# A change to a kernel

A Trainium2 kernel in Tile. Each change is traced through the code before it is run; then its result is given, and at the end why.

## The inputs

From the reference program:

~~~python
D_MODEL = 1024
BATCH = 1
SEQ = 128
DEPTH = 2
DEC_BATCH = 1
DEC_SEQ = 512
PAST_LEN = 128
GRID_W = 64
HEAD_DIM = 64
N_EVEN = (DEPTH + 1) // 2
N_ODD = DEPTH // 2
H_A = 8
Q_RANK = 256
KV_RANK = 128
NOPE_A = 64
ROPE_A = 32
V_A = 64
QK_A = NOPE_A + ROPE_A
H_B = 8
NA_ROWS = 8
NA_COLS = 16
H_C = 8
KV_C = 2
H_D = 8
KV_D = 2
SWA_HALF = 128
QBLOCK = 128
ROPE_THETA = 10000.0
EPS = 1e-6
NEG_INF = -1e30
EVEN_SPLITS = (Q_RANK, KV_RANK, ROPE_A, H_A * V_A, H_B * HEAD_DIM, H_B * HEAD_DIM, H_B * HEAD_DIM, H_B * HEAD_DIM)
EVEN_IN = sum(EVEN_SPLITS)
EVEN_MIX = H_A * V_A + H_B * HEAD_DIM
ODD_SPLITS = (H_C * HEAD_DIM, KV_C * HEAD_DIM, KV_C * HEAD_DIM, H_C * HEAD_DIM, H_D * HEAD_DIM, KV_D * HEAD_DIM, KV_D * HEAD_DIM, H_D * HEAD_DIM)
ODD_IN = sum(ODD_SPLITS)
ODD_MIX = H_C * HEAD_DIM + H_D * HEAD_DIM
kernel_name = 'hybrid_diffusion_prefix_trunk_step'
~~~

The reference program's inputs, by name, type and shape:

~~~text
x_prompt: float32 [1, 128, 1024]
x_sample: float32 [1, 512, 1024]
cache_mla_ckv: float32 [1, 1, 128, 128]
cache_mla_krope: float32 [1, 1, 128, 32]
cache_na_k: float32 [1, 1, 8, 128, 64]
cache_na_v: float32 [1, 1, 8, 128, 64]
cache_gqa_k: float32 [1, 1, 2, 128, 64]
cache_gqa_v: float32 [1, 1, 2, 128, 64]
cache_swa_k: float32 [1, 1, 2, 128, 64]
cache_swa_v: float32 [1, 1, 2, 128, 64]
c: float32 [1, 1024]
c_ctx: float32 [1024]
norm_g: float32 [2, 1024]
w_mod: float32 [2, 1024, 3072]
b_mod: float32 [2, 3072]
w_in_even: float32 [1, 1024, 2976]
mla_qa_g: float32 [1, 256]
w_q_up: float32 [1, 256, 768]
mla_kva_g: float32 [1, 128]
w_kv_up: float32 [1, 128, 1024]
mla_q_g: float32 [1, 96]
mla_k_g: float32 [1, 96]
na_q_g: float32 [1, 64]
na_k_g: float32 [1, 64]
na_rpb: float32 [1, 8, 15, 31]
w_out_even: float32 [1, 1024, 1024]
w_in_odd: float32 [1, 1024, 2560]
gqa_q_g: float32 [1, 64]
gqa_k_g: float32 [1, 64]
swa_q_g: float32 [1, 64]
swa_k_g: float32 [1, 64]
swa_sink: float32 [1, 8]
w_out_odd: float32 [1, 1024, 1024]
~~~

## The kernel

This version passes the check below. Parts that the changes do not touch are left out, as marked.

~~~python
from contextlib import ExitStack
import numpy as np
import concourse.bass as bass
import concourse.tile as tile
from concourse import mybir
from concourse._compat import with_exitstack
F32 = mybir.dt.float32
F32R = mybir.dt.float32r
AF = mybir.ActivationFunctionType
OP = mybir.AluOpType
AX = mybir.AxisListType
PSUM = bass.MemoryType.PSUM
DRAM = bass.MemoryType.DRAM
D = 1024
EPS = 1e-6
# ... lines 16 to 23 left out
NW, NRAW = 9, 4
# ... lines 25 to 28 left out
def trunk_kernel(ctx: ExitStack, tc: tile.TileContext, a: dict):
    nc = tc.nc
    V, S, G, T = nc.vector, nc.scalar, nc.gpsimd, nc.tensor
    dma = nc.sync.dma_start
    def pool(name, side="left", bufs=1, space=None):
        kw = dict(name=name, bufs=bufs, reuse_waits="tile")
        if space is not None:
            kw["space"] = space
        else:
            kw["side"] = side
        return tc.alloc_tile_pool(**kw)
    psum = pool("psum", space=PSUM)
    def ps_s():
        return psum.tile([128, 2, 512], F32, tag="S", name="ps_s", bufs=2)
    def ps_t():
        return psum.tile([128, 512], F32, tag="T", name="ps_t", bufs=4)
    def f32(ap):
        return ap.bitcast(F32)
    const = pool("const")
    wp = pool("wp")
# ... lines 49 to 58 left out
    dma(out=cT, in_=a["cT"])
    dma(out=cols, in_=a["cols"])
    dma(out=ident, in_=a["ident"])
    V.memset(sc, 0.0)
    ce = const.tile([128, 8, 2], F32, name="ce")
    S.activation(out=ce, in_=cT, func=AF.Exp, scale=-1.0)
    V.tensor_scalar(out=ce, in0=ce, scalar1=1.0, scalar2=None, op0=OP.add)
    V.reciprocal(out=ce, in_=ce)
    V.tensor_tensor(out=sc[:, :, 0:2], in0=cT, in1=ce, op=OP.mult)
    for l in range(2):
        V.tensor_scalar(out=bs1[:, 8 * l:8 * l + 8], in0=cols[:, C_B + 24 * l + 8:C_B + 24 * l + 16],
                        scalar1=1.0, scalar2=None, op0=OP.add)
    V.tensor_scalar(out=gcol[:, 0:1], in0=cols[:, C_NAQ:C_NAQ + 1], scalar1=-(64 ** -0.5), scalar2=None, op0=OP.mult)
    V.tensor_scalar(out=gcol[:, 1:2], in0=cols[:, C_NAK:C_NAK + 1], scalar1=1.0, scalar2=None, op0=OP.mult)
    V.tensor_scalar(out=gcol[:, 2:3], in0=cols[:, C_MQ:C_MQ + 1], scalar1=-(96 ** -0.5), scalar2=None, op0=OP.mult)
    V.tensor_scalar(out=gcol[:, 3:4], in0=cols[:, C_MK:C_MK + 1], scalar1=1.0, scalar2=None, op0=OP.mult)
    epsc = const.tile([128, 1], F32, name="epsc")
    V.memset(epsc, EPS)
    def rstd(p, ss, n, d, nm, bias=None):
        w = p.tile([128, n], F32, tag="rw" + nm, name="rw", bufs=2)
        y = p.tile([128, n], F32, tag="ry" + nm, name="ry", bufs=2)
        t = p.tile([128, n], F32, tag="rt" + nm, name="rt", bufs=2)
        S.activation(out=y, in_=ss, func=AF.Ln, scale=1.0 / d, bias=epsc if bias is None else bias)
        if bias is None:
            V.tensor_scalar(out=w, in0=ss, scalar1=-0.5 / d, scalar2=-0.5 * EPS, op0=OP.mult, op1=OP.add)
        else:
            V.tensor_scalar(out=w, in0=ss, scalar1=1.0 / d, scalar2=bias, op0=OP.mult, op1=OP.add)
            V.tensor_scalar(out=w, in0=w, scalar1=-0.5, scalar2=None, op0=OP.mult)
        hold["act"] = S.activation(out=y, in_=y, func=AF.Exp, scale=-0.5).ins
        if n == 1:
            V.scalar_tensor_tensor(out=t, in0=y, scalar=y, in1=w, op0=OP.mult, op1=OP.mult)
        else:
            V.tensor_tensor(out=t, in0=y, in1=y, op=OP.mult)
            V.tensor_tensor(out=t, in0=t, in1=w, op=OP.mult)
        V.scalar_tensor_tensor(out=y, in0=t, scalar=1.5, in1=y, op0=OP.add, op1=OP.mult)
        return y
    def seg(src, off, n, nseg=1, stride=0):
        X = src.shape[1]
# ... lines 97 to 121 left out
    st = {"load": 0, "conv": 0}
    def load_raw():
# ... lines 124 to 129 left out
        if NRAW <= i < 8:
            t = yBt.rearrange("p a n -> p (a n)")[:, 512 * (i - NRAW):512 * (i - NRAW) + 512]
        else:
            t = wp.tile([128, 512], F32, tag="raw", name="raw", bufs=NRAW)
        hold["raw"] = dma(out=t[:, 0:ns * n].rearrange("p (s n) -> p s n", s=ns), in_=f(k)).ins
        raws[i] = t
    hold = {}
    def split_w(dst_hi, dst_lo, src, i):
        S.activation(out=dst_hi, in_=src, func=AF.Copy)
        (V if i % 2 else G).tensor_tensor(out=dst_lo, in0=src, in1=f32(dst_hi), op=OP.subtract)
    def after(key, f):
        with tc.issue_after(hold[key]):
            f()
    wextra = []
    def wtile():
# ... lines 145 to 150 left out
        return wp.tile([128, 2, 512], F32R, tag="W", name="W", bufs=NW)
    def conv(odd=None):
        i = st["conv"]
        if i >= len(pieces):
            return
        st["conv"] += 1
        c, k = pieces[i]
        _, ns, n = chunks[c]
        w = ns * n
        t = wtile()
        r = raws.pop(i)
        split_w(t[:, 0, 0:w], t[:, 1, 0:w], r[:, 0:w], i if odd is None else odd)
        W[c, k] = t
        if i < 4:
            after("raw", load_raw)
        elif i >= 8:
            load_raw()
    PASS = ((0, 0), (0, 1), (1, 0))
    def wmod_load(p, l, c0s, n, bufs):
        t = p.tile([128, 8, len(c0s) * n], F32, tag="wm", name="wm", bufs=bufs)
        src = a["w_mod"]
        for i, c0 in enumerate(c0s):
            hold["wm"] = dma(out=t[:, :, i * n:(i + 1) * n],
                in_=bass.AP(tensor=src.tensor, offset=src.offset + l * D * 3 * D + c0,
                            ap=[[3 * D, 128], [128 * 3 * D, 8], [1, n]])).ins
# ... lines 176 to 181 left out
        S.activation(out=out, in_=ps[:, 0:n], func=AF.Copy)
    def mod_cols(p, ms, ps):
# ... lines 184 to 186 left out
        V.tensor_reduce(out=mc, in_=ps[:, 0:256].rearrange("p (u g v) -> p u v g", u=2, g=4)[:, :, 0:2], axis=AX.X, op=OP.add)
        return mc
    def mod_T(l, j, p, ms, ps):
        mc = mod_cols(p, ms, ps)
        V.tensor_scalar(out=modS[:, l, j, :], in0=mc[:, 0], scalar1=bs1[:, 8 * l + j:8 * l + j + 1],
                        scalar2=cols[:, C_G + 8 * l + j:C_G + 8 * l + j + 1], op0=OP.add, op1=OP.mult)
        V.tensor_scalar(out=modB[:, l, j, :], in0=mc[:, 1], scalar1=cols[:, C_B + 24 * l + j:C_B + 24 * l + j + 1],
                        scalar2=None, op0=OP.add)
    def mod_G(l, i, p, ms, ps):
        mc = mod_cols(p, ms, ps)
        for u in range(2):
            j = 2 * i + u
            V.tensor_scalar(out=modG[:, l, j, :], in0=mc[:, u],
                            scalar1=cols[:, C_B + 24 * l + 16 + j:C_B + 24 * l + 17 + j], scalar2=None, op0=OP.add)
    def gate_rows(l, p, which, tag=None):
        gb = p.tile([128, 1024], F32, tag=tag or "gb%d" % which, name="gb%d" % which, bufs=1)
        for h in range(2):
            ps = ps_t()
            for i in range(4):
                T.transpose(ps[:, 128 * i:128 * i + 128], modG[:, l, 4 * h + i, which:which + 1].to_broadcast([128, 128]),
# ... lines 207 to 209 left out
    def xrow(x, t, perm):
        if t == 4:
            return a["x_prompt"]
        src = a["x_sample"]
        if perm:
            return bass.AP(tensor=src.tensor, offset=src.offset + 16 * t * D, ap=[[D, 16], [64 * D, 8], [1, D]])
        return src[128 * t:128 * t + 128, :]
    def norm_rows(p, x):
        j = yBt.rearrange("p a n -> p (a n)")[:, 1536:2560]
        ss = p.tile([128, 1], F32, tag="nss", name="nss", bufs=2)
        S.activation(out=j, in_=x, func=AF.Square, accum_out=ss)
        r = rstd(p, ss, 1, D, "n")
        V.tensor_scalar(out=x, in0=x, scalar1=r, scalar2=None, op0=OP.mult)
    def h_evac(hT, l, j, n0, n, ps, p, v, mix=False):
        sc_, sh_ = modS[:, l, j, v:v + 1], modB[:, l, j, v:v + 1]
        hi, lo = hT[:, j, 0, n0:n0 + n], hT[:, j, 1, n0:n0 + n]
        hold["h"] = S.activation(out=hi, in_=ps, func=AF.Identity, scale=sc_, bias=sh_).ins
# ... lines 227 to 229 left out
        else:
            V.tensor_scalar(out=t, in0=ps, scalar1=sc_, scalar2=sh_, op0=OP.mult, op1=OP.add)
        (V if mix and j % 2 or l == 0 and j == 7 else G).tensor_tensor(out=lo, in0=t, in1=f32(hi), op=OP.subtract)
    def tok_units(hT, t, c, c0, c1, post, last):
        box = {}
        def unit(k0):
            def f():
                if k0 == 0:
                    box["ps"] = ps_t()
                ps = box["ps"]
# ... lines 240 to 243 left out
                if last:
                    conv()
                    conv()
# ... lines 247 to 250 left out
    def gate_units(hT, c, c0, dst, p, last, bufs=2):
        box = {}
        def unit(hf, k0):
            def f():
                if hf == 0 and k0 == 0:
                    box["g"] = dst()
                if k0 == 0:
                    box["ps"] = ps_t()
                ps, g = box["ps"], box["g"]
# ... lines 260 to 264 left out
                if last and hf == 1:
                    conv()
                    conv()
# ... lines 268 to 276 left out
    filler = []
    credit = [0.0]
    rest = [0]
    def fill(ns):
        credit[0] += ns
        while len(filler) > rest[0] and credit[0] > 0:
            c, f = filler.pop(0)
# ... lines 284 to 289 left out
    def emit(units):
        for _, f in units:
# ... lines 292 to 299 left out
    def softmax_fin(P, den, n, w):
        V.reciprocal(out=den, in_=den)
        G.tensor_tensor(out=P, in0=P, in1=den[:, :, None].to_broadcast([128, n, w]), op=OP.mult)
# ... lines 303 to 309 left out
    def band_pair(p, Q, KH, KL, Vt, nb, sink, y, g, perm, budget, mid=None, late=False, pre=None):
# ... lines 311 to 314 left out
        def scores(j):
# ... lines 316 to 329 left out
            if sink is not None and j < 4:
                n = w + 1
                G.tensor_copy(out=P[:, :, w:n], in_=sink[2][:, :, None])
            den = p.tile([128, 2], F32, tag="den", name="den", bufs=4)
            if j < 4:
                n0 = BANDS[j][3]
                for e in range(2):
                    V.tensor_tensor_reduce(out=P[:, e, 0:w], in0=s[:, e, 0:w], in1=nb[e][:, n0:n0 + w], scale=1.0,
                                           scalar=3e38 if sink is None else sink[e][1], op0=OP.add, op1=OP.min,
                                           accum_out=m[:, e:e + 1])
                src = P
            else:
                V.tensor_reduce(out=m, in_=s[:, :, 0:w], axis=AX.X, op=OP.min)
# ... lines 343 to 346 left out
            for e in range(2):
                S.activation(out=P[:, e, 0:n], in_=src[:, e, 0:n], func=AF.Exp, scale=-1.0, bias=m[:, e:e + 1],
                             accum_out=den[:, e:e + 1])
            if sink is not None and j == 4:
# ... lines 351 to 353 left out
                V.tensor_tensor(out=den, in0=den, in1=es, op=OP.add)
            if j < 4 and late:
                V.reciprocal(out=den, in_=den)
                G.tensor_copy(out=rden[:, j].rearrange("p (e d) -> p e d", e=2), in_=den[:, :, None].to_broadcast([128, 2, 64]))
# ... lines 358 to 363 left out
            else:
                G.tensor_tensor(out=P[:, :, 0:w], in0=P[:, :, 0:w], in1=den[:, :, None].to_broadcast([128, 2, w]),
# ... lines 366 to 393 left out
        def out():
            o = ps_t()
            parts = (("c", 0, 2, 0), ("c", 11, 2, 256), (0, 1, 2, 0), (1, 2, 3, 0), (2, 6, 3, 128), (3, 10, 2, 256))
            for i, (kc, i0, nj, q0) in enumerate(parts):
                for e in range(2):
                    T.matmul(o[64 * e:64 * e + 64, q0:q0 + 128 * nj], lhsT=Vt(kc, e),
                             rhs=PT[e][:, i0:i0 + 3 * (nj - 1) + 1:3, :], start=(i == 0), stop=(i == len(parts) - 1),
# ... lines 401 to 427 left out
    class Full:
        def __init__(self, p, npair, prep, score, Vt, y, gates, g0, perm, budget, tail=None):
            self.__dict__.update(locals())
            self.P, self.PT, self.Pp = {}, {}, {}
        def gate(self, i):
            return self.gates[self.g0 + i]
        def s_step(self, h, t):
# ... lines 435 to 440 left out
            V.tensor_reduce(out=m, in_=s[:, :, 0:320], axis=AX.XY, op=OP.min)
            S.activation(out=P.rearrange("p (u n) -> p u n", u=2), in_=s[:, :, 0:320], func=AF.Exp, scale=-1.0, bias=m,
                         accum_out=den)
# ... lines 444 to 446 left out
        def p_step(self, i):
# ... lines 448 to 454 left out
            V.tensor_reduce(out=m, in_=s[:, :, 0:128], axis=AX.X, op=OP.min)
            for e in range(2):
                S.activation(out=P[:, e, :], in_=s[:, e, 0:128], func=AF.Exp, scale=-1.0, bias=m[:, e:e + 1],
                             accum_out=den[:, e:e + 1])
# ... lines 459 to 523 left out
    def hi_lo(p, hi, lo, src, gain=None):
# ... lines 525 to 535 left out
    def lo_of(out, src, hi, gain=None):
# ... lines 537 to 546 left out
    def k_dup(K, e, dst, src, gain=None):
# ... lines 548 to 555 left out
    y0 = pool("y0", side="right")
# ... lines 557 to 559 left out
    yAt = y0.tile([128, 4, 640], F32, name="yAt")
    yBt = yBp.tile([128, 4, 640], F32, name="yBt")
    upraw = yAt.rearrange("p a n -> p (a n)")
    yA = [yAt[:, i, :] for i in range(4)]
    yB = [yBt[:, i, :] for i in range(4)]
# ... lines 565 to 577 left out
    for t in range(5):
        x = sp.tile([128, 1024], F32, name="x%d" % t)
        dma(out=x, in_=xrow(None, t, False))
# ... lines 581 to 613 left out
        src = ps.rearrange("p (i n) -> p i n", i=4)
# ... lines 615 to 625 left out
    def start_mod(q, ms):
# ... lines 627 to 630 left out
        V.tensor_reduce(out=mc, in_=pc.rearrange("p (u g v) -> p u v g", u=4, g=4)[:, :, 0:2], axis=AX.X, op=OP.add)
        for i in range(2):
            j = 2 * q + i
            V.tensor_scalar(out=modS[:, 0, j, :], in0=mc[:, i], scalar1=bs1[:, j:j + 1],
                            scalar2=cols[:, C_G + j:C_G + j + 1], op0=OP.add, op1=OP.mult)
            V.tensor_scalar(out=modB[:, 0, j, :], in0=mc[:, 2 + i], scalar1=cols[:, C_B + j:C_B + j + 1],
                            scalar2=None, op0=OP.add)
# ... lines 638 to 652 left out
    def start_hs(q, ms):
        start_mod(q, ms)
        for j in (2 * q, 2 * q + 1):
            start_h(j)
            after("h", conv)
# ... lines 658 to 666 left out
    for _ in range(NW - 8):
        conv()
# ... lines 669 to 677 left out
    for e in range(2):
        G.memset(f32(KLB[e])[64 - 64 * e:128 - 64 * e, :], 0.0)
    def brow(t, r0, n):
        dma(out=t, in_=bass.AP(tensor=rows.tensor, offset=rows.offset + r0, ap=[[0, 128], [1, n]]))
    for e in range(2):
        for h0 in (0, 64):
            dma(out=naK[h0:h0 + 64, e], in_=a["nakT"][64 * e:64 * e + 64])
    dma(out=naV, in_=a["nav"])
    dma(out=maskB, in_=a["maskB"])
# ... lines 687 to 691 left out
    def b_cache(p):
        kn = bp.tile([128, 128], F32, tag="kn", name="kn", bufs=1)
        hold["kn"] = G.tensor_tensor(out=kn, in0=qk[p][:, 4, 128:256], in1=nakrow, op=OP.mult).ins
        dma(out=a["new_na_k"][2 * p:2 * p + 2].rearrange("h t d -> t h d"),
            in_=kn.rearrange("t (h d) -> t h d", h=2))
        hold["nav"] = dma(out=a["new_na_v"][2 * p:2 * p + 2].rearrange("h t d -> t h d"),
                          in_=vv[p][:, 4, :].rearrange("t (h d) -> t h d", h=2)).ins
    def b_post(p):
        def f(t, ps):
# ... lines 701 to 703 left out
            sq = bp.tile([128, 256], F32, tag="sq", name="sq", bufs=2)
            S.activation(out=sq, in_=q, func=AF.Square)
            ss = bp.tile([128, 4], F32, tag="ss", name="ss", bufs=2)
            V.tensor_reduce(out=ss, in_=sq.rearrange("p (h d) -> p h d", h=4), axis=AX.X, op=OP.add)
            r = rstd(bp, ss, 4, 64, "b")
            qv = q.rearrange("p (h d) -> p h d", h=4)
            G.tensor_tensor(out=qv, in0=qv, in1=r[:, :, None].to_broadcast([128, 4, 64]), op=OP.mult)
# ... lines 711 to 739 left out
    def b_bias(p):
        nb = []
        for e in range(2):
            r = bp.tile([128, 384], F32, tag="rpb", name="rpb", bufs=2)
            dma(out=r, in_=a["rpbT"][2 * p + e])
            t = bp.tile([128, 1152], F32, tag="nb", name="nb", bufs=2)
            G.memset(t[:, 256:384], 0.0)
            G.memset(t[:, 768:896], 0.0)
            G.tensor_tensor(out=t[:, 0:256], in0=maskB[:, 0:256], in1=r[:, 0:256], op=OP.subtract)
            G.tensor_tensor(out=t[:, 384:768], in0=maskB[:, 256:640], in1=r, op=OP.subtract)
            G.tensor_tensor(out=t[:, 896:1152], in0=maskB[:, 640:896], in1=r[:, 128:384], op=OP.subtract)
# ... lines 751 to 753 left out
    kr = e0p.tile([128, 6, 32], F32, name="kr")
    lats = {}
    def e0_post(t, ps):
        j = bp.tile([128, 256], F32, tag="sq", name="sq", bufs=2)
        ss = e0p.tile([128, 2], F32, tag="ess2", name="ess2", bufs=2)
        S.activation(out=j, in_=ps[:, 0:256], func=AF.Square, scale=1.0 / 16, accum_out=ss[:, 0:1])
        S.activation(out=j[:, 0:128], in_=ps[:, 256:384], func=AF.Square, scale=128 ** -0.5, accum_out=ss[:, 1:2])
        S.activation(out=kr[:, t, :], in_=ps[:, 384:416], func=AF.Copy)
        r = rstd(e0p, ss, 2, 1, "l")
        l = e0p.tile([128, 384], F32, tag="lat", name="lat", bufs=5)
        V.scalar_tensor_tensor(out=l[:, 0:256], in0=ps[:, 0:256], scalar=r[:, 0:1], in1=erow[:, 0:256],
                               op0=OP.mult, op1=OP.mult)
        V.scalar_tensor_tensor(out=l[:, 256:384], in0=ps[:, 256:384], scalar=r[:, 1:2], in1=erow[:, 256:384],
                               op0=OP.mult, op1=OP.mult)
        if t == 4:
            dma(out=a["new_mla_ckv"], in_=l[:, 256:384])
            dma(out=a["new_mla_krope"], in_=kr[:, 4, :])
# ... lines 771 to 775 left out
    for z, t0, n in groups:
        S.activation(out=sq0[:, t0:t0 + n], in_=z[:, :, 0:256], func=AF.Square)
        V.tensor_reduce(out=ss0[:, 4 * t0:4 * (t0 + n)], in_=sq0[:, t0:t0 + n].rearrange("p t (h d) -> p (t h) d", d=64),
                        axis=AX.X, op=OP.add)
    for z, t0, n in groups:
        S.activation(out=vv[0][:, t0:t0 + n], in_=z[:, :, 256:384], func=AF.Copy)
    r0 = rstd(bp, ss0, 20, 64, "b0")
    hold0 = hold["act"]
    for z, t0, n in groups:
        holdn = V.tensor_tensor(out=qk[0][:, t0:t0 + n].rearrange("p t (h d) -> p t h d", d=64),
                        in0=z[:, :, 0:256].rearrange("p t (h d) -> p t h d", d=64),
                        in1=r0[:, 4 * t0:4 * (t0 + n)].rearrange("p (t h) -> p t h", h=4)[:, :, :, None].to_broadcast([128, n, 4, 64]),
                        op=OP.mult).ins
    b_cache(0)
    with tc.issue_after(hold["nav"]):
        brow(erow, R_QA, 384)
        dma(out=kr[:, 5, :], in_=a["krope_c"])
        dma(out=upraw[:, 0:1024], in_=a["w_kv_up"])
        for k in range(2):
            dma(out=upraw[:, 1024 + 768 * k:1792 + 768 * k], in_=a["w_q_up"][128 * k:128 * k + 128, :])
    for p in range(4):
        if p == 0:
            u = gate_units(hT, "BP%d" % p, 384, new_gB, bp, True)
            with tc.issue_after(holdn):
                emit(u[:-4])
            with tc.issue_after(hold0), tc.issue_after(holdn):
                emit(u[-4:])
        if p == 0:
            with tc.issue_after(hold["kn"]):
# ... lines 805 to 810 left out
        if p < 3:
            b_new(p + 1)
            for t in range(5):
                filler.extend(tok_units(hT, t, "BP%d" % (p + 1), 0, 384, b_post(p + 1), False))
        else:
            for t in range(5):
                filler.extend(tok_units(hT, t, "E0", 0, 416, e0_post, t == 4))
# ... lines 818 to 822 left out
        drain()
    bp.release()
    ga = pool("ga")
    at = pool("at")
    Aq = at.tile([128, 5, 8, 96], F32, name="Aq")
    Ak = at.tile([128, 6, 8, 96], F32, name="Ak")
    Av = at.tile([128, 6, 8, 64], F32, name="Av")
    ep = pool("ep")
    wq = ep.tile([128, 2, 2, 768], F32R, name="wq")
    wkv = ep.tile([128, 2, 1024], F32R, name="wkv")
    ropeE = ep.tile([128, 2, 5, 32], F32, name="ropeE")
    tabs = ep.tile([128, 4, 5, 32], F32, name="tabs")
    krow = ep.tile([128, 128], F32, name="krow")
    ckT = ep.tile([128, 128], F32, name="ckT")
    ck2 = ep.tile([128, 2, 128], F32R, name="ck2")
    dma(out=ropeE, in_=a["ropeE"])
    brow(krow, R_MQ, 128)
    dma(out=ckT, in_=a["ckvT"])
    for i in range(4):
        base, r0 = ropeE[:, i % 2], (i // 2) * 64 + (i % 2) * 32
        G.tensor_tensor(out=tabs[:, i], in0=base, in1=krow[:, None, r0:r0 + 32].to_broadcast([128, 5, 32]), op=OP.mult)
    split_w(wkv[:, 0, :], wkv[:, 1, :], upraw[:, 0:1024], 0)
    for k in range(2):
        split_w(wq[:, k, 0, :], wq[:, k, 1, :], upraw[:, 1024 + 768 * k:1792 + 768 * k], 1)
    hi_lo(ep, ck2[:, 0, :], ck2[:, 1, :], ckT)
    krs = ep.tile([128, 6], F32, name="krs")
    def e_rope_k(t):
        j = ep.tile([128, 32], F32, tag="kj", name="kj", bufs=2)
        S.activation(out=j, in_=kr[:, t, :], func=AF.Square, accum_out=krs[:, t:t + 1])
        V.tensor_scalar(out=krs[:, t:t + 1], in0=krs[:, t:t + 1], scalar1=1.0 / 96, scalar2=EPS, op0=OP.mult, op1=OP.add)
        rot = ep.tile([128, 32], F32, tag="rot", name="rot", bufs=2)
        tt = min(t, 4)
        V.tensor_tensor(out=rot, in0=kr[:, t, :], in1=tabs[:, 2, tt, :], op=OP.mult)
        if t < 4:
            m2 = ep.tile([128, 32], F32, tag="m2", name="m2", bufs=2)
            V.tensor_tensor(out=m2[:, 0:16], in0=kr[:, t, 16:32], in1=tabs[:, 3, tt, 0:16], op=OP.mult)
            V.tensor_tensor(out=m2[:, 16:32], in0=kr[:, t, 0:16], in1=tabs[:, 3, tt, 16:32], op=OP.mult)
            V.tensor_tensor(out=rot, in0=rot, in1=m2, op=OP.add)
        return rot
    def e_kv(t, lhs):
        ps = ps_s()
        for u in range(2):
            for i, (x, y) in enumerate(PASS):
                hold["mm"] = T.matmul(ps[:, u, :], lhsT=lhs(x), rhs=wkv[:, y, 512 * u:512 * u + 512], start=(i == 0),
                                      stop=(i == 2)).ins
        rot = e_rope_k(t)
        pv = ps.rearrange("p u (h x) -> p (u h) x", x=128)
        V.tensor_copy(Ak[:, t, :, 0:64], pv[:, :, 0:64])
        S.activation(out=Av[:, t], in_=pv[:, :, 64:128], func=AF.Copy)
        sq = ep.tile([128, 8, 96], F32, tag="esq", name="esq", bufs=1)
        S.activation(out=sq[:, :, 0:64], in_=pv[:, :, 0:64], func=AF.Square)
        ss = ep.tile([128, 8], F32, tag="ess", name="ess", bufs=2)
        V.tensor_reduce(out=ss, in_=sq[:, :, 0:64], axis=AX.X, op=OP.add)
        r = rstd(ep, ss, 8, 96, "k", krs[:, t:t + 1])
        rb = r[:, :, None]
        G.tensor_tensor(out=Ak[:, t, :, 0:64], in0=Ak[:, t, :, 0:64], in1=rb.to_broadcast([128, 8, 64]), op=OP.mult)
        G.tensor_tensor(out=Ak[:, t, :, 64:96], in0=rot[:, None, :].to_broadcast([128, 8, 32]),
                        in1=rb.to_broadcast([128, 8, 32]), op=OP.mult)
    def e_q(t, LT):
        ps = ps_s()
        for u in range(2):
            n = 0
            for k in range(2):
                for x, y in PASS:
                    T.matmul(ps[:, u, 0:384], lhsT=LT[:, x, 128 * k:128 * k + 128],
                             rhs=wq[:, k, y, 384 * u:384 * u + 384], start=(n == 0), stop=(n == 5))
                    n += 1
        sq = ep.tile([128, 8, 96], F32, tag="esq", name="esq", bufs=1)
        pq = ps[:, :, 0:384]
        S.activation(out=sq.rearrange("p (u h) d -> p u (h d)", u=2), in_=pq, func=AF.Square)
        S.activation(out=Aq[:, t].rearrange("p (u h) d -> p u (h d)", u=2), in_=pq, func=AF.Copy)
        ss = ep.tile([128, 8], F32, tag="ess", name="ess", bufs=2)
        V.tensor_reduce(out=ss, in_=sq, axis=AX.X, op=OP.add)
        r = rstd(ep, ss, 8, 96, "q")
        V.tensor_tensor(out=Aq[:, t], in0=Aq[:, t], in1=r[:, :, None].to_broadcast([128, 8, 96]), op=OP.mult)
        x = Aq[:, t, :, 64:96]
        cg = tabs[:, 0, t, None, :].to_broadcast([128, 8, 32])
        if t == 4:
            G.tensor_tensor(out=x, in0=x, in1=cg, op=OP.mult)
            return
        m1 = ep.tile([128, 8, 32], F32, tag="qm1", name="qm1", bufs=1)
        m2 = ep.tile([128, 8, 32], F32, tag="qm2", name="qm2", bufs=1)
        G.tensor_tensor(out=m1, in0=x, in1=cg, op=OP.mult)
        for i in range(2):
            G.tensor_tensor(out=m2[:, :, 16 * i:16 * i + 16], in0=Aq[:, t, :, 80 - 16 * i:96 - 16 * i],
                            in1=tabs[:, 1, t, None, 16 * i:16 * i + 16].to_broadcast([128, 8, 16]), op=OP.mult)
        V.tensor_tensor(out=x, in0=m1, in1=m2, op=OP.add)
    def e_up(t):
        l = lats.pop(t)
        ps = ps_t()
        transposes(ps, [l[:, 128 * i:128 * i + 128] for i in range(3)])
        LT = ep.tile([128, 2, 384], F32R, tag="LT", name="LT", bufs=1)
        hi_lo(ep, LT[:, 0, :], LT[:, 1, :], ps[:, 0:384])
        e_q(t, LT)
        e_kv(t, lambda x: LT[:, x, 256:384])
    for i in range(3):
        filler.extend(gate_units(hT, "GA", 128 * i, new_gA, ep, False, 1))
    e_kv(5, lambda x: ck2[:, x, :])
    for t in range(5):
        e_up(t)
        fill(EFILL)
    drain()
    tail = gate_units(hT, "GA", 384, new_gA, ep, False, 1)
    after("mm", lambda: emit(tail))
    after("act", lambda: [conv() for _ in range(8)])
    ep.release()
    e0p.release()
    hp.release()
    ap = pool("ap")
    partd = pool("partd", space=DRAM)
    parts = [partd.tile([640, 1024], F32, name="part%d" % l) for l in range(2)]
    def split_y(p, yt, src, t, i):
        r = S.activation(out=yt[:, :, 0, :], in_=src[:, :, 128 * t:128 * t + 128], func=AF.Copy).ins
        (V if i % 2 else G).tensor_tensor(out=yt[:, :, 1, :], in0=src[:, :, 128 * t:128 * t + 128],
                                          in1=f32(yt[:, :, 0, :]), op=OP.subtract)
        return r
    def part_units(l, src, p, gates, xin):
        out = []
        def split(t):
            yts[l, t] = p.tile([128, 4, 2, 128], F32R, tag="ytp", name="ytp", bufs=1)
            split_y(p, yts[l, t], src, t, t + l)
        for t in range(5):
            for hf in range(2):
                box = {}
                def unit(u, t=t, hf=hf, box=box):
                    def f():
                        rows_, cs = slice(128 * t, 128 * t + 128), slice(512 * hf, 512 * hf + 512)
# ... lines 950 to 957 stand in the diff
                            k = EARLY[l][i]
                            for j, (x, y) in enumerate(PASS):
                                T.matmul(ps, lhsT=yts[l, t][:, i, x, :], rhs=W["WO%d%d" % (l, hf), k][:, y, :],
                                         start=(i == 0 and j == 0), stop=(i == 3 and j == 2))
                            if t == 4:
                                conv()
# ... lines 964 to 973 stand in the diff
    yts = {}
    def mod_units(p, l, what):
        out = []
        for i in range(4 if what == "gate" else 8):
            box = {}
            def ld(i=i, box=box):
                if what == "gate":
                    box["wm"] = wmod_load(p, l, (2048 + 256 * i,), 256, 2)
                else:
                    box["wm"] = wmod_load(p, l, (1024 + 128 * i, 128 * i), 128, 2)
            def mv(i=i, box=box):
                box["ms"] = p.tile([128, 256], F32, tag="ms", name="ms", bufs=2)
                matvec(box["wm"], 256, box["ms"], ps_t())
            def tr(i=i, box=box):
                (mod_G if what == "gate" else mod_T)(l, i, p, box["ms"], ps_t())
            out.append((ld, mv, tr))
        return out
    mods = mod_units(ap, 0, "gate") + mod_units(ap, 1, "ss") + mod_units(ap, 1, "gate")
    mods[0][0]()
    mods[1][0]()
    for i, (ld, mv, tr) in enumerate(mods):
# ... lines 995 to 998 left out
        filler += [(1000, f), (250, tr)]
    AK = {}
    gmq, gmk = gcol[:, 2:3], gcol[:, 3:4]
    def a_prep(h):
# ... lines 1003 to 1005 left out
        transposes(p1, [Ak[:, t, h, :] for t in range(4)])
# ... lines 1007 to 1010 left out
        transposes(p3, [Ak[:, 5, h, :], Ak[:, 4, h, :], Aq[:, 4, h, :]])
# ... lines 1012 to 1016 left out
        if t == 4:
            for i, (x, y) in enumerate(PASS):
                T.matmul(s, lhsT=t_[x][:, 1280:1408], rhs=t_[y][:, 640:768], start=(i == 0), stop=(i == 2))
            return
        for i, (x, y) in enumerate(PASS):
            for u in range(2):
                T.matmul(s[:, u, 0:320], lhsT=t_[x][:, 768 + 128 * t:896 + 128 * t], rhs=t_[y][:, 320 * u:320 * u + 320],
                         start=(i == 0), stop=(i == 2))
    gA_rows = {}
    def gate_unit(v):
        def f():
            gA_rows[v] = gate_rows(0, ap, v, "gb")
        return (900, f)
    pu = part_units(0, yBt, ap, gA_rows, lambda t: xrow(None, t, False))
    pu = [gate_unit(0)] + pu[:16] + [gate_unit(1)] + pu[16:]
    mix = filler[8:]
    lead = filler[:8]
    filler.clear()
    for i in range(4):
        filler.extend([(BUDA, lambda: None)] + lead[2 * i:2 * i + 2])
    while mix or pu:
        filler.extend(mix[:1] + pu[:1] + mix[1:2] + pu[1:2])
        del mix[:2], pu[:2]
    Full(ap, 4, a_prep, a_score, lambda kc, h: Av[:, kc, h, :], yA, gA, 0, True, BUDA).run()
    drain()
    def late_chunk(l, ps, yt, hf, i, i0=0, c0=0, c1=512):
        k = LATE[l][i]
# ... lines 1044 to 1047 left out
        S.activation(out=yt[:, :, 0, :], in_=src[:, i0:i1, 0:128], func=AF.Copy)
        V.tensor_tensor(out=yt[:, :, 1, :], in0=src[:, i0:i1, 0:128], in1=f32(yt[:, :, 0, :]), op=OP.subtract)
    def out_proj(l, src, p, gbs, start, half, done, first=None):
# ... lines 1051 to 1058 left out
        def load(t):
            q = ldp if l or t % 2 == 0 else p
            xres[t] = q.tile([128, 1024], F32, tag="xres", name="xres", bufs=5 if l else 1)
            dma(out=xres[t], in_=parts[l][128 * t:128 * t + 128, :])
# ... lines 1063 to 1072 left out
        for t in range(5):
# ... lines 1074 to 1080 left out
            for hf, c0, c1 in steps:
# ... lines 1082 to 1089 left out
                cs = slice(512 * hf + c0, 512 * hf + c1)
                tmp = p.tile([128, c1 - c0], F32, tag="otmp%d" % (c1 - c0), name="otmp", bufs=2 if l else 1)
                V.tensor_tensor(out=tmp, in0=ps, in1=gbs[int(t == 4)][:, cs], op=OP.mult)
                V.tensor_tensor(out=xres[t][:, cs], in0=xres[t][:, cs], in1=tmp, op=OP.add)
                half(t, cs, xres[t])
            done(t, xres[t])
    ap.release()
    at.release()
    ga.release()
    yBp.release()
    ldp = pool("ld", side="right")
    cp1 = pool("cp1")
    hp = pool("hT1")
    hT1 = hp.tile([128, 8, 2, 640], F32R, name="hT1")
    x1d = pool("x1d", space=DRAM)
    x1 = x1d.tile([640, 1024], F32, name="x1")
    wxc = pool("wxc")
    wextra.append((wxc, "Wc", 7))
    op = pool("op")
    ropeO = cp1.tile([128, 2, 5, 64], F32, name="ropeO")
    orow = cp1.tile([128, 520], F32, name="orow")
    nsink = cp1.tile([128, 8], F32, name="nsink")
    qscale = cp1.tile([128, 1], F32, name="qscale")
    kvC = cp1.tile([128, 5, 256], F32, name="kvC")
    V.memset(qscale, -(64 ** -0.5))
    gC, gD = [], []
    def new_g(lst):
        def f():
# ... lines 1118 to 1121 left out
    def tables(i, eng=G):
        t = cp1.tile([128, 2, 5, 64], F32, tag="tab%d" % (i % 2), name="tab", bufs=1)
        for u in range(2):
            r0 = 128 * i + 64 * u
            eng.tensor_tensor(out=t[:, u], in0=ropeO[:, u], in1=orow[:, None, r0:r0 + 64].to_broadcast([128, 5, 64]),
                            op=OP.mult)
        otabs[i] = t
    def rope_o(m1, m2, x, n, t, tab):
        def tb(u, c0, c1):
            return tab[:, u, t, None, c0:c1].to_broadcast([128, n, c1 - c0])
        V.tensor_tensor(out=m1, in0=x, in1=tb(0, 0, 64), op=OP.mult)
        if t < 4:
            for i in range(2):
                V.tensor_tensor(out=m2[:, :, 32 * i:32 * i + 32], in0=x[:, :, 32 - 32 * i:64 - 32 * i],
                                in1=tb(1, 32 * i, 32 * i + 32), op=OP.mult)
    def norm_rope(t, ps, parts):
        n = sum(x[0] for x in parts)
        sq = cp1.tile([128, 6, 64], F32, tag="sq", name="sq", bufs=1)
        m1 = cp1.tile([128, 6, 64], F32, tag="m1", name="m1", bufs=1)
        m2 = cp1.tile([128, 6, 64], F32, tag="m2", name="m2", bufs=1)
        S.activation(out=sq[:, 0:n], in_=heads(ps[:, 0:64 * n]), func=AF.Square)
        h = 0
        for k, tab, _ in parts:
            rope_o(m1[:, h:h + k], m2[:, h:h + k], heads(ps[:, 64 * h:64 * (h + k)]), k, t, tab)
            h += k
        ss = cp1.tile([128, 8], F32, tag="ss", name="ss", bufs=2)
        V.tensor_reduce(out=ss[:, 0:n], in_=sq[:, 0:n], axis=AX.X, op=OP.add)
        r = rstd(cp1, ss[:, 0:n], n, 64, "o%d" % n)
        if t < 4:
            G.tensor_tensor(out=m1[:, 0:n], in0=m1[:, 0:n], in1=m2[:, 0:n], op=OP.add)
        h = 0
        for k, _, dst in parts:
            (G if k == 4 else V).tensor_tensor(out=dst, in0=m1[:, h:h + k],
                                               in1=r[:, h:h + k, None].to_broadcast([128, k, 64]), op=OP.mult)
# ... lines 1156 to 1160 left out
    def kv_out(kv, kname, vname):
        for nm, c0 in ((kname, 0), (vname, 128)):
            dma(out=a[nm].rearrange("h t d -> t h d"), in_=heads(kv[:, 4, c0:c0 + 128]))
# ... lines 1164 to 1175 left out
    def q_prep(src, i):
        Q = [cp.tile([128, 640], F32R, tag="Q", name="Q", bufs=4) for _ in range(2)]
# ... lines 1178 to 1184 left out
    def k_prep(kv, ctx_k, front):
        KH = [cp.tile([128, 896], F32R, tag="KH", name="KH", bufs=2) for _ in range(2)]
        KL = [cp.tile([128, 896], F32R, tag="KL", name="KL", bufs=2) for _ in range(2)]
# ... lines 1188 to 1199 left out
    qc = [new_qt(cp1, 2), new_qt(cp1, 2)]
    xns = {}
    def l1_start():
        dma(out=ropeO, in_=a["ropeO"])
        brow(orow, R_GQ, 520)
    def l1_half(t, cs, x):
        hf = cs.start // 512
# ... lines 1207 to 1209 left out
        r = S.activation(out=xns[t][0][:, cs], in_=x[:, cs], func=AF.Square, accum_out=xns[t][1][:, hf:hf + 1])
        if (t, hf) == (0, 1):
            hold["sq"] = r.ins
            after("sq", lambda: [conv(1) for _ in range(3)])
    def l1_norm(t, x):
        dma(out=x1[128 * t:128 * t + 128, :], in_=x)
        xn, ss2 = xns.pop(t)
        ss = op.tile([128, 1], F32, tag="nss", name="nss", bufs=2)
        V.tensor_tensor(out=ss, in0=ss2[:, 0:1], in1=ss2[:, 1:2], op=OP.add)
        r = rstd(op, ss, 1, D, "n")
        hold["xn"] = V.tensor_scalar(out=xn, in0=x, scalar1=r, scalar2=None, op0=OP.mult).ins
        if t == 0:
            with tc.issue_after(hold["xn"]), tc.issue_after(hold["act"]):
                for _ in range(4):
                    conv(1)
        if t == 1:
            def rows_():
# ... lines 1227 to 1229 left out
            after("xn", rows_)
# ... lines 1231 to 1254 left out
    after("h", lambda: [conv() for _ in range(8)])
    l1_c1(3)
    l1_c1(4)
    ldp.release()
    op.release()
    cp = pool("cp", side="right")
    yCt = yAt
# ... lines 1262 to 1264 left out
    dma(out=ctxk[:, 0, :], in_=a["gkT"])
    dma(out=ctxk[:, 1, :], in_=a["skT"])
    dma(out=ctxv[:, 0, :], in_=a["gv"])
    dma(out=ctxv[:, 1, :], in_=a["sv"])
    conv()
    wxc.release()
    for i in range(4):
        filler.extend(gate_units(hT1, "GC", 128 * i, new_g(gC), cp, i == 3))
    tables(3)
    for t in range(5):
        filler.extend(tok_units(hT1, t, "C2", 0, 512, cpost(qc[1], kvD, 0, 3, ("new_swa_k", "new_swa_v")), t == 4))
# ... lines 1276 to 1296 left out
    def c_half(i, budget, tail):
# ... lines 1298 to 1300 left out
        Full(c2, 2, prep, lambda h, t, s: c_score(4 * i + h, t, s), lambda kc, h: Vc(kc, 4 * i + h),
             [yCt[:, 2 * i + j, :] for j in range(2)], gC, 2 * i, False, budget, tail).run()
# ... lines 1303 to 1305 left out
    qd = [new_qt(cp, 1), new_qt(cp1, 2)]
    for t in range(5):
        filler.extend(tok_units(hT1, t, "D1", 0, 512, dpost(qd), t == 4))
    for i in range(NGD):
        filler.extend(gate_units(hT1, "GD", 128 * i, new_g(gD), cp, False))
    kd = []
    c_half(1, BUDC1, lambda: kd.extend(k_prep(kvD, ctxk[:, 1, :], True)))
    drain()
    KHd, KLd = kd
    maskD = new_qt(cp1, 2).rearrange("p t n -> p (t n)")[:, 0:1152]
    dma(out=maskD, in_=a["maskD"])
# ... lines 1317 to 1320 left out
    filler.extend(gu)
    yd, gD_rows, first = [], [], {}
    def d_start():
        drain()
        hp.release()
        wx2 = pool("wx2")
        y1d = pool("y1d")
        dp = pool("dp")
        wextra.append((wx2, "Wd", 3))
        yd.extend((y1d.tile([128, 4, 640], F32, name="yDt"), dp, y1d, wx2))
        gD_rows.extend(gate_rows(1, y1d, v) for v in range(2))
        for _ in range(3):
            conv()
        filler.extend(part_units(1, yCt, dp, gD_rows, lambda t: x1[128 * t:128 * t + 128, :]))
    for p in range(4):
        rest[0] = 4 if p == 3 else 0
        def Vt(kc, e, p=p):
            c0 = 64 * (p // 2)
            if kc == "c":
                return ctxv[:, 1, c0:c0 + 64]
            return kvD[:, 4 if kc == "p" else kc, 128 + c0:192 + c0]
        def mid(p=p):
            if p < 3:
                nxt.append(q_prep(qd[(p + 1) // 2], (p + 1) % 2))
                return
            yt = yd[2].tile([128, 3, 2, 128], F32R, name="yt0")
# ... lines 1347 to 1353 left out
            filler.extend([(1920, early(0)), (1920, early(1))])
# ... lines 1355 to 1357 left out
                  lambda c0, c1, p=p: yd[0][:, p, c0:c1], gD[p], False, BUDD if p else BUDD0, mid, True,
                  d_start if p == 0 else None)
    drain()
    yDt, dp, y1d, wx2 = yd
    dp.release()
    dp0.release()
    cp.release()
    ldp = pool("ld2")
    op = pool("op2")
    def l1_out(t, cs, x):
        dma(out=a["y_prompt"][:, cs] if t == 4 else a["y_sample"][128 * t:128 * t + 128, cs], in_=x[:, cs])
    out_proj(1, yDt, op, gD_rows, lambda: None, l1_out, lambda t, x: None, first)
    for p in (op, ldp, y1d, wx2, cp1, y0, x1d, partd, wp, const, psum):
        p.release()
_OUTS = [("y_prompt", (128, 1024)), ("y_sample", (512, 1024)), ("new_mla_ckv", (128, 128)), ("new_mla_krope", (128, 32)),
         ("new_na_k", (8, 128, 64)), ("new_na_v", (8, 128, 64)), ("new_gqa_k", (2, 128, 64)), ("new_gqa_v", (2, 128, 64)),
         ("new_swa_k", (2, 128, 64)), ("new_swa_v", (2, 128, 64))]
_SHAPES = [(1, 128, 1024), (1, 512, 1024), (1, 1, 128, 128), (1, 1, 128, 32), (1, 1, 8, 128, 64), (1, 1, 8, 128, 64),
           (1, 1, 2, 128, 64), (1, 1, 2, 128, 64), (1, 1, 2, 128, 64), (1, 1, 2, 128, 64)]
def _constants():
    out = {"ident": np.eye(128, dtype=np.float32)}
    def rope(rot, perm):
        quarter = rot // 4
        t = np.arange(512)
        inv = (10000.0 ** (-np.arange(quarter, dtype=np.float32) / np.float32(quarter))).astype(np.float32)
# ... lines 1383 to 1388 left out
        C = np.concatenate([c, c], -1).reshape(4, 128, rot)
        Z = np.concatenate([-s, s], -1).reshape(4, 128, rot)
        r = np.zeros((128, 2, 5, rot), np.float32)
# ... lines 1392 to 1398 left out
    for j, k0, n in ((3, 32, 256), (1, 0, 384), (0, 0, 256)):
        qc = 16 * j + q // 8
        kc = k0 + np.arange(n) // 8
        cs = np.clip(qc - 8, 0, 48)[:, None]
        mb.append((kc[None] >= cs) & (kc[None] < cs + 16))
# ... lines 1404 to 1409 left out
def kernel(**inputs):
# ... lines 1411 to 1417 left out
    A["x_sample"], A["x_prompt"] = i["x_sample"][0], i["x_prompt"][0]
# ... lines 1419 to 1438 left out
    A["ckvT"] = i["cache_mla_ckv"][0, 0].T
# ... lines 1440 to 1461 left out
    return tuple(r.results[0]["out_" + name].reshape(s) for (name, _), s in zip(_OUTS, _SHAPES))
~~~

## The check

Each version is built for the chip and then run in the instruction-level simulator with its race detector on. The run must end, and the outputs must be finite and agree with the reference within bounds. A version can fail by a data race, a semaphore race, a deadlock, NaN or inf, wrong values, a read of memory that it has not written, or a refusal by the build. The simulator fills memory that was never written with NaN and refuses most reads of bytes that still belong to an earlier tile. Tile gives a tile its slot at its first write; tiles of one tag take their slots in the order in which the code first writes them, while other ready work may be reordered; a deadlock over slots is found when the kernel is built.

## Change 1, to the kernel above

~~~diff
--- before.py
+++ after.py
@@ -950,8 +950,6 @@
                         if u == 0:
                             if hf == 0 and (l, t) not in yts:
                                 split(t)
-                            box["x"] = p.tile([128, 512], F32, tag="xb", name="xb", bufs=1)
-                            dma(out=box["x"], in_=xin(t)[:, cs])
                             box["ps"] = ps_t()
                         ps = box["ps"]
                         for i in (2 * u, 2 * u + 1):
@@ -964,10 +962,9 @@
                         if u == 1:
                             c = p.tile([128, 512], F32, tag="part", name="part", bufs=2)
                             V.tensor_tensor(out=c, in0=ps, in1=gates[int(t == 4)][:, cs], op=OP.mult)
-                            V.tensor_tensor(out=c, in0=c, in1=box["x"], op=OP.add)
                             if hf == 1 and t < 4:
                                 split(t + 1)
-                            dma(out=parts[l][rows_, cs], in_=c)
+                            G.dma_start(out=parts[l][rows_, cs], in_=c, accum_op=OP.add)
                     return f
                 out += [(1280, unit(0)), (1280, unit(1))]
         return out
~~~

### Trace

1. Hunk one removes, in `unit(0)` of `part_units`, the tile `box["x"]` (pool `p`, tag "xb", bufs=1, [128, 512] F32) and its load `dma(out=box["x"], in_=xin(t)[:, cs])`. Hunk two removes the vector add of `box["x"]` into `c`. It also replaces the sync-queue store to `parts[l][rows_, cs]` with `G.dma_start(..., in_=c, accum_op=OP.add)`. PSUM, tag "part" (bufs=2), `yts` and the conv calls are untouched.

2. What value should `parts[l]` hold? Before the change, c = ps * gate + x, where x comes from `xin(t)`. For l=0 that is `xrow(None, t, False)`, the input rows; for l=1 it is `x1[128 * t:128 * t + 128, :]`. The plain store overwrote `parts[l]`. After the change the value is old(`parts[l]`) + ps * gate. The residual must therefore already be in `parts[l]` before each accumulate.

3. Who writes `parts[l]` first? It is allocated by `parts = [partd.tile([640, 1024], F32, name="part%d" % l) for l in range(2)]` in the DRAM pool `partd`, opened directly before. The printed accesses are the store in `part_units` and the read `dma(out=xres[t], in_=parts[l][128 * t:128 * t + 128, :])` in `out_proj`. The diff adds no prefill such as a copy of `xin(t)` into `parts`. The argument `xin` of `part_units` now has no printed user.

4. Could an omitted line prefill it? `parts` comes into being at its printed line. Lines between there and the first unit that are left out are 995 to 998, inside the loop over `mods`, and 1003 to 1016, inside `a_prep` and the score function. The old version overwrote every element of `parts` through `unit(1)`: t = 0..4, hf = 0, 1 gives rows 0..639 and columns 0..1023, so the passing code needed no prefill. The diff leaves those lines unchanged. A prefill there would have been dead work, and none is visible.

5. First trip by hand: l=0, t=0, hf=0. `rows_` is 0:128 and `cs` is 0:512. `unit(0)` takes `ps_t()` and runs i = 0, 1; `unit(1)` runs i = 2, 3 and stops the group at i=3, j=2. Then c = ps * gate. The Pool DMA reads `parts[0][0:128, 0:512]`, adds c and writes back. Those 256 KiB of DRAM have had no writer. An accumulate reads its destination, as the Trainium skill's DMA page says, so this is a read of memory never written. The simulator holds NaN there, and NaN + c is NaN.

6. Middle trip: l=0, t=2, hf=1 covers rows 256:384, columns 512:1024, again visited only once. Last trip: t=4, hf=1 covers rows 512:640. No block is visited twice, so no earlier accumulate initializes any of them. Each is the same unwritten read.

7. Is the instruction legal? Accumulation during DMA is SWDGE only, and `G` is `nc.gpsimd`, which meets that rule. Source and destination are both F32, so there is no cast. The source is SBUF tile `c` and the destination DRAM; PSUM is not involved. Rows of the destination are distinct, so no element is named twice. The build has no reason here to refuse it.

8. Is there a race? The accumulate reads and writes `parts[l][rows_, cs]`. Blocks are disjoint between units, and the later read in `out_proj` is a tracked RAW on the DRAM tile. Tile emits the semaphores for that pair and for reuse of slot `c` across bufs=2. The DMA page warns against accumulates in flight beside accesses to the same bytes; disjoint blocks close that here.

9. Space and slots: tag "xb" disappears from `ap` and `dp`, which frees 2 KiB per partition in each. Nothing grows. Removing the load also removes waits on `x1` for l=1, and no other printed unit relies on those.

10. How does the fault show itself first? There are two candidates: a refusal as an unwritten read, or NaN carried onward. The simulator fills unwritten memory with NaN, and its stated refusal is for bytes that still belong to an earlier tile. `partd` is a fresh DRAM pool, and the other printed DRAM pool, `x1d`, is opened later, so no earlier tile's data lies beneath it. The accumulating DMA is therefore likely to run and produce NaN in `parts[0]`. The next printed read of it is `load(t)` in `out_proj`, the DMA from `parts[l]` into `xres[t]`. Had the DRAM been zero instead, the residual x would be missing and the values would be wrong.

11. Weighing: the missing initial contents of `parts` are certain on every schedule, since no order supplies a writer. The forecast is failure, with NaN appearing from the first accumulate. The unwritten-read label is the near alternative, because the root cause is exactly that, and plain wrong values come third.

Verdict before the run: it produces NaN or inf (chance of passing: 3 in 100).

### Result

The version produced NaN or inf.

~~~text
NonfiniteError: part0_3451 has 131072 nan elements, 100%
~~~

## Trying a fix

Step 5 found this fault: `part0_3451` is `parts[0]`, accumulated onto without a first write. The 131072 NaN elements, 100%, match the 128 × 1024 block that `load(t)` reads. The repair must store `xin(t)` in each block, for both layers, before its accumulate; `unit(0)` serves both.

~~~diff
--- before.py
+++ after.py
@@ -951,4 +951,5 @@
                             if hf == 0 and (l, t) not in yts:
                                 split(t)
+                            dma(out=parts[l][rows_, cs], in_=xin(t)[:, cs])
                             box["ps"] = ps_t()
                         ps = box["ps"]
~~~

Each block now receives the residual by a plain DRAM-to-DRAM copy in `unit(0)`, and the accumulate in `unit(1)` adds `c`. Tile should make the accumulate wait for the copy, and `load(t)` for the accumulate. No on-chip tile is added, so no space total rises. The remaining risk is how the tools treat an accumulate between DRAM tile accesses from two queues; that seems small against the restored sum. Chance of passing: 86 in 100.

The patched version passed the check.

The run confirms that a plain write of each block before its accumulate cures the fault in both layers; the patched version was not run on a chip. The tile "xb" and the vector add stay gone. The patch brings back one DMA from `xin(t)` per block, now DRAM to DRAM, and each accumulate has to wait for it. One copy of whole rows per `t` at `hf == 0` would be another place, untested. That `load(t)` reported the message is likely, not shown by the run.

## Why change 1 failed

The deciding rule is the Trainium skill's DMA page's, that an accumulate reads its destination, together with the check's NaN fill. Before the change, the plain store overwrote each block without reading it, and `box["x"]` carried the residual.

A chip would be harmed too (not run): the add would start from whatever the DRAM held, and the residual is lost in any case.

The trace in hindsight. The forecast was right, by the real cause. Step 5 decided it, and its 256 KiB holds: 128 x 512 x 4 = 262144 bytes. Steps 2 and 3 found the missing residual and prefill.

Step 4 is false in "1003 to 1016" as omitted lines: the omissions are 1003 to 1005, 1007 to 1010 and 1012 to 1016, with `transposes` calls printed between. Step 4 also rested on those unseen lines; the result settles that no prefill supplied the reported part of `parts[0]`.

Step 10 left open a refusal against carried NaN; the result settles NaN. A path on through `xres[t]` to the outputs is not shown by the run: the message names the DRAM tile. Step 11 has NaN "appearing from the first accumulate". It arises there, but the size in the message exceeds one accumulate's 65536 elements and points to the later full-row load as the likely place of the report.

To carry over. When a plain store to a DRAM tile becomes an accumulating DMA, find the write that puts the starting value into every accumulated element first, and check that it supplies any term the change removed from the source.
